# A change to a kernel

A Trainium2 kernel in raw Bass. Each change is traced through the code before it is run; then its result is given, and at the end why.

## The inputs

From the reference program:

~~~python
D_MODEL = 1024
BATCH = 1
SEQ = 256
DEPTH = 2
EPS = 1e-6
NEG_INF = -1e30
FORCE_SCORE = 1e9
HEAD_DIM = 64
ATT_SCALE = HEAD_DIM ** -0.5
NSA_HEADS = 8
NSA_KV_GROUPS = 2
NSA_HPG = NSA_HEADS // NSA_KV_GROUPS
CMP_LEN = 32
CMP_STRIDE = 16
CMP_HIDDEN = 2 * HEAD_DIM
SEL_LEN = 64
SEL_TOPN = 16
WINDOW = 512
NSA_QBLOCK = 64
SB_HEADS = 8
SB_QBLOCK = 128
NSA_Q_W = NSA_HEADS * HEAD_DIM
NSA_KV_W = NSA_KV_GROUPS * HEAD_DIM
NSA_GATE_W = 3 * NSA_HEADS
SB_W = SB_HEADS * HEAD_DIM
ATT_SPLIT_W = [NSA_Q_W] + [NSA_KV_W] * 6 + [NSA_GATE_W] + [SB_W] * 3
ATT_IN_W = sum(ATT_SPLIT_W)
ATT_OUT_W = NSA_Q_W + SB_W
HGRN_EXPAND = 128
HGRN_HEADS = D_MODEL // HGRN_EXPAND
HGRN_DK = HGRN_EXPAND
HGRN_W = HGRN_HEADS * HGRN_DK
HGRN_DV = D_MODEL // HGRN_HEADS
HGRN_CHUNK = 64
REC_IN_W = 2 * HGRN_W + 2 * HGRN_HEADS * HGRN_DV
MOE_GROUPS = 4
MOE_EPG = 8
MOE_EXPERTS = MOE_GROUPS * MOE_EPG
MOE_TOPK = 2
MOE_FF = 256
N_ATT = (DEPTH + 1) // 2
N_REC = DEPTH // 2
~~~

The reference program's inputs, by name, type and shape:

~~~text
x: float32 [1, 256, 1024]
norm_mix: float32 [2, 1024]
norm_ffn: float32 [2, 1024]
att_w_in: float32 [1, 1024, 2840]
att_w_out: float32 [1, 1024, 1024]
cmp_pe_k: float32 [1, 32, 64]
cmp_w1_k: float32 [1, 2048, 128]
cmp_w2_k: float32 [1, 128, 64]
cmp_pe_v: float32 [1, 32, 64]
cmp_w1_v: float32 [1, 2048, 128]
cmp_w2_v: float32 [1, 128, 64]
rec_w_in: float32 [1, 1024, 4096]
rec_lb_logits: float32 [2, 1024]
rec_gnorm: float32 [1, 128]
rec_w_out: float32 [1, 1024, 1024]
moe_w_grp: float32 [2, 1024, 4]
moe_b_grp: float32 [2, 4]
moe_w_exp: float32 [2, 1024, 32]
moe_b_exp: float32 [2, 32]
moe_w_gate: float32 [2, 32, 1024, 256]
moe_w_up: float32 [2, 32, 1024, 256]
moe_w_down: float32 [2, 32, 256, 1024]
final_norm: float32 [1024]
~~~

## The kernel

This version passes the check below. Parts that the changes do not touch are left out, as marked.

~~~python
from contextlib import ExitStack
import concourse.bass as bass
from concourse import mybir
F32 = mybir.dt.float32
F32R = mybir.dt.float32r
I32 = mybir.dt.int32
ALU = mybir.AluOpType
ACT = mybir.ActivationFunctionType
AX = mybir.AxisListType
P = 128
T = 256
TT = T // P
D = 1024
KD = D // P
# ... lines 15 to 17 left out
DH = 64
# ... lines 19 to 27 left out
GR, EPG = 4, 8
NE = GR * EPG
# ... lines 30 to 33 left out
NQ = NE // QE
# ... lines 35 to 77 left out
class Chain:
    def __init__(self, eng, semaphore, base=0):
        self.eng, self.semaphore, self.base, self.n = eng, semaphore, base, 0
    def __call__(self, ins):
        self.n += 1
        ins.then_inc(self.semaphore, 1)
# ... lines 84 to 106 left out
def hybrid_trunk(nc, x, norm_mix, norm_ffn, att_w_in, att_w_out, cmp_pe_k, cmp_w1_k, cmp_w2_k, cmp_pe_v,
                 cmp_w1_v, cmp_w2_v, rec_w_in, rec_lb_logits, rec_gnorm, rec_w_out, moe_w_grp, moe_b_grp,
                 moe_w_exp, moe_b_exp, moe_w_gate, moe_w_up, moe_w_down, final_norm, out):
    ctx = ExitStack()
    with ctx:
        address = {}
        def sb(name, shape, dt=F32):
            address[name] = (nc.sbuf_base + 31) // 32 * 32
            return ctx.enter_context(nc.sbuf_tensor(name, shape, dt))
# ... lines 116 to 121 left out
        ring = sb("ring", [P, NU, UW])
        h = sb("h", [P, TT, D])
        xg = sb("xg", [P, TT, D])
        xT = sb("xT", [P, KD, T])
        xg_parts = xg[:, :, :].rearrange("p t (k j) -> p t k j", k=KD)
        gain = sb("gain", [P, D])
        ident = sb("ident", [P, P])
        ones = sb("ones", [P, P])
        earlier = sb("earlier", [P, P])
        iota_slot = sb("iota_slot", [P, CAP])
        rank = sb("rank", [P, NE])
        iota_i = sb("iota_i", [P, NE], I32)
        norm_sum = sb("norm_sum", [P, 2 * NL + 1, TT])
        norm_part = sb("norm_part", [P, 2, TT, 4])
# ... lines 136 to 143 stand in the diff
        member = sb("member", [P, TT, NE])
        slot_of = sb("slot_of", [P, TT, NE])
        share = sb("share", [P, TT, NE])
        weight = sb("weight", [P, 2, TT])
        passes_f = sb("passes_f", [P, PASS_MAX])
        passes = [sb(f"passes{l}", [1, 1], I32) for l in range(NL)]
        lb_rows = sb("lb_rows", [P, P])[:, :]
        gnorm = sb("gnorm", [P, RV])[:, :]
        arena_t = sb("arena", [P, 19600])
# ... lines 153 to 158 stand in the diff
        qT = a(4, T)
        kv2 = a(2, NSA_G + 1, T)
        ksw = a(2, T)
        vsw = a(TT, 280)
        scores_at = a.at
        scores = a(2, HPG, T)
        probsT = a(2, TT, 512)
        cp = a(TT, NSA_H, 32)
        pcT = a(NSA_G, T)
        w2 = a(2, DH)
        pe_rows = a(2, P)
        causal = a(2, P)
        cmp_bias = a(2)
        cmp_x = a(2, 2 * NC)
# ... lines 173 to 212 left out
        states = [xT[:, 0:4, :].rearrange("p k t -> p (k t)"), xT[:, 4:8, :].rearrange("p k t -> p (k t)"),
# ... lines 214 to 226 left out
        x_hi = rounded("x_hi", [P, KD, T], "xT")
# ... lines 228 to 242 left out
        mix_lo = rounded("mix_lo", [P, 8, T], "xT")
        def quarter_hi(r):
            return w_hi[:, r % 4 // 2, :, r % 2 * P:(r % 2 + 1) * P]
        def quarter_lo(base, r):
            return w_lo[:, RING_SLOT[base + r // 4], :, r % 4 * P:(r % 4 + 1) * P]
        def quarter(base, r):
            return ring[:, RING_SLOT[base + r // 4], :]\
                .rearrange("p (k n) -> p k n", k=KD)[:, :, r % 4 * P:(r % 4 + 1) * P]
        def half_parts(base, m):
            return w_hi[:, m % 2], w_lo[:, RING_SLOT[base + m // 2], :, m % 2 * 256:(m % 2 + 1) * 256]
        def split_low(eng, base, r, stage):
            eng.wait_ge(s["w_high"], HIGH_BEFORE[stage] + r + 1)
            on_dve = stage == "kv" or stage == "rec" and r % 2 == 0
            eng.tensor_tensor(quarter_lo(base, r), quarter(base, r), quarter_hi(r).bitcast(F32), ALU.subtract)\
                .then_inc(s["w_low_dve" if on_dve else "w_low_pool"], 1)
# ... lines 258 to 263 stand in the diff
        hid_t = a(FF)
        hid = a(FF)
        hidT = a(KF, P)
        a.at = tail + RH * T
        square_moe = a(D)
        moe_end = a.at
        gatheredT = xT[:, 0:4, :].rearrange("p k t -> p (k t)").rearrange("p (k c) -> p k c", k=KD)
        y_rows = xT[:, 4:8, :].rearrange("p k t -> p (k t)")
        block = ctx.enter_context(nc.Block())
        def arrival(u, n=0):
            return s[f"unit{RING_SLOT[u]}_loaded"], 32 * (RING_LOADS[u] + n)
        def load(sp, dst, parts, arrived):
            for i, (part, src) in enumerate(parts):
                sp.dma_start(part(dst), src).then_inc(arrived if i < 2 else s["cmp_w1_rest"], 16)
# ... lines 278 to 358 left out
            for t in range(TT):
                sp.wait_ge(s["xg_done"], 2 * 2 * NL + t + 1)
                sp.dma_start(out[0, t * P:(t + 1) * P, :], xg[:, t, :]).then_inc(s["out_done"], 16)
            sp.wait_ge(s["out_done"], 16 * TT)
        @block.gpsimd
        def _(pool):
            link = Chain(pool, s["pool_chain"])
            def gain_load(v):
                src = [norm_mix[0], norm_ffn[0], norm_mix[1], norm_ffn[1], final_norm][v]
                if v:
                    pool.wait_ge(s["xg_done"], TT * v)
                pool.dma_start(gain[:, :], src.partition_broadcast(P)).then_inc(s["gain_loaded"], 16)
            def route_load(l):
                if l:
                    pool.wait_ge(s["route_used"], l)
                pool.dma_start(w_route[:, :, 0:GR], moe_w_grp[l].rearrange("(p k) n -> p k n", k=KD))\
# ... lines 375 to 383 stand in the diff
                               pattern=[[-1, P]], channel_multiplier=1).then_inc(s["ident_done"], 1)
            pool.memset(eps_col[:, :], EPS).then_inc(s["eps_done"], 1)
            pool.memset(kv2[:, :, NSA_G, :], 0.0).then_inc(s["kv2_zero"], 1)
            link(pool.memset(causal[:, :, :], 0.0))
            link(pool.affine_select(out=causal[:, 1, :], in_=causal[:, 1, :], compare_op=ALU.is_ge, fill=NEG,
                                    base=0, pattern=[[-1, P]], channel_multiplier=1))
            link(pool.memset(cmask[:, :, :], 0.0))
            link(pool.memset(cvis[:, :, :], 1.0))
            for dst, fill in ((cmask, NEG), (cvis, 0.0)):
                link(pool.affine_select(out=dst[:, :, :], in_=dst[:, :, :], compare_op=ALU.is_ge, fill=fill,
                                        base=1 - CMP_LEN, pattern=[[P, TT], [-CMP_STRIDE, NC]],
                                        channel_multiplier=1))
            link(pool.memset(later_all[:, :], -1.0))
            link(pool.affine_select(out=later_own[:, :], in_=later_all[:, :], compare_op=ALU.is_ge, fill=0.0,
                                    base=0, pattern=[[-1, P]], channel_multiplier=1))
            link(pool.memset(cp[:, :, :, :], 0.0))
            link(pool.memset(hv4[:, :, :, :], 0.0))
            link(pool.memset(ones[:, :], 1.0))
            link(pool.affine_select(out=earlier[:, :], in_=ones[:, :], compare_op=ALU.is_gt, fill=0.0, base=0,
                                    pattern=[[1, P]], channel_multiplier=-1))
            link(pool.iota(iota_i[:, :], pattern=[[1, NE]], base=0, channel_multiplier=0))
            link(pool.tensor_copy(rank[:, :], iota_i[:, :]))
            link(pool.tensor_scalar(iota_slot[:, :], rank[:, 0:CAP], 1.0, None, ALU.add))
            link(pool.tensor_scalar(rank[:, :], rank[:, :], 1.0 / 64, None, ALU.mult))
            link(pool.memset(before_query, 0.0))
            link(pool.affine_select(out=before_query, in_=before_query, compare_op=ALU.is_gt, fill=NEG, base=0,
                                    pattern=[[1, P]], channel_multiplier=-1))
            link(pool.tensor_copy(before_r[:, :], before_query))
            pool.tensor_copy(ident_r[:, :], ident[:, :]).then_inc(s["const_done"], 1)
            route_load(0)
            gain_load(1)
            for r in range(ATT_QUARTERS):
                split_low(pool, U_QB, r, "att")
            for r in range(MIX_QUARTERS):
                split_low(pool, U_WO, r, "mix0")
            gain_load(2)
            rlink = Chain(pool, s["pool_rec_chain"])
            pool.wait_ge(s["xg_done"], 3 * TT)
            rlink(pool.memset(reset, 1.0))
            pool.memset(reset.rearrange("p (c i) -> p c i", i=CH)[:, :, 0:1], 0.0).then_inc(s["rec_const"], 1)
            route_load(1)
            def left(hh):
                sl = slice(4 * hh, 4 * hh + 4)
                cum = rB[:, sl, :].rearrange("p h (c i) -> p (h c) i", i=CH)
                pool.wait_ge(s["rec_cum"], hh + 1)
                pool.tensor_tensor(rD[:, sl, :].rearrange("p h (c i) -> p (h c) i", i=CH),
                                   cum[:, :, CH - 1:CH].broadcast_to([P, 4 * NCH, CH]), cum, ALU.subtract)\
                    .then_inc(s["rec_left"], 1)
            def k_out(hh):
                sl = slice(4 * hh, 4 * hh + 4)
                pool.wait_ge(s["rec_exps"], 4 * hh + 4)
                pool.tensor_tensor(rD[:, sl, :], rD[:, sl, :], rA[:, sl, :], ALU.mult)\
                    .then_inc(s["rec_kout"], 1)
            def k_in(hh):
                sl = slice(4 * hh, 4 * hh + 4)
# ... lines 439 to 450 left out
                    k_in((m - 8) // 2)
            gain_load(3)
            pool.wait_ge(s["rec_kout"], 2)
            pool.wait_ge(s["rec_kin"], 2)
            pool.wait_ge(s["w_low_pool"], LOW_POOL["mix1"])
            aMv = aM.rearrange("p h t -> p (h t)").rearrange("p (g t) -> p g t", t=P)
            pool.memset(aMv[0:CH, :, CH:P], 0.0).then_inc(s["rec_zero"], 1)
            pool.memset(aMv[CH:P, :, 0:CH], 0.0).then_inc(s["rec_zero"], 1)
            pool.wait_ge(s["rec_zero"], 2)
            for b in range(4):
                pool.wait_ge(s["rec_a_copied"], 2 * b + 2)
                v = aMv[:, 4 * b:4 * b + 4, :]
                pool.affine_select(out=v, in_=v, compare_op=ALU.is_ge, fill=0.0, base=0,
                                   pattern=[[0, 4], [1, P]], channel_multiplier=-1)\
                    .then_inc(s["rec_a_masked"], 1)
# ... lines 466 to 472 stand in the diff
        @block.scalar
        def _(act):
            link = Chain(act, s["act_chain"])
            def norm(v, t, buf):
                if v == 0:
                    act.wait_ge(s[f"x_loaded{t}"], 16)
                    act.wait_ge(s["eps_done"], 1)
                else:
                    act.wait_ge(s["h_done"], H_NEEDED[v][t])
                link(act.activation(buf, h[:, t, :], ACT.Square, accum_out=norm_sum[:, v, t:t + 1]))
                rstd(v, t)
            def rstd(v, t):
                link(act.activation(norm_sum[:, v, t:t + 1], norm_sum[:, v, t:t + 1], ACT.Ln,
                                    bias=eps_col[:, 0:1], scale=1.0 / D))
                act.activation(norm_rstd[:, v, t:t + 1], norm_sum[:, v, t:t + 1], ACT.Exp, scale=-0.5)\
                    .then_inc(s["norm_rstd"], 1)
            def split_high(base, r, before=0):
                if r % 4 == 0:
                    act.wait_ge(*arrival(base + r // 4, before))
                act.activation(quarter_hi(r), quarter(base, r), ACT.Copy).then_inc(s["w_high"], 1)
            def split_mix(l, r, before):
                if r == 0:
                    act.wait_ge(*((s["rec_psum"], REC_QUARTERS) if l else (s["proj_psum"], 12)))
                if r >= 4:
                    act.wait_ge(s["mix_psum"], 8 * l + r // 2 * 2 - 2)
                split_high(BASE_REC + 8 if l else U_WO, r, before)
            def mix_and_norm(l, before):
                v = 2 * l + 1
                for m in range(4):
                    for r in (2 * m + 4, 2 * m + 5):
                        if r < MIX_QUARTERS:
                            split_mix(l, r, before)
                    for t in range(TT):
                        act.wait_ge(s["h_done"], 12 * l + 2 * m + t + 1)
                        link(act.activation(square_moe[:, 0:256], h[:, t, m * 256:(m + 1) * 256], ACT.Square,
                                            accum_out=norm_part[:, l, t, m:m + 1]))
                        if m == 3:
                            link(act.activation(square_moe[:, 0:4], norm_part[:, l, t, :], ACT.Copy,
                                                accum_out=norm_sum[:, v, t:t + 1]))
# ... lines 512 to 517 stand in the diff
                               bank(2 * t).rearrange("p (k t) -> p k t", k=4), ACT.Copy)\
                    .then_inc(s["xT_front"], 1)
            act.preload_act_table_set("natural_log_exp_and_others")
            act.dma_start(gain[:, :], norm_mix[0].partition_broadcast(P)).then_inc(s["gain_first"], 16)
            for i, pe in enumerate((cmp_pe_k, cmp_pe_v)):
                act.dma_start(pe_rows[0:LP, i, :], pe[0].rearrange("(j two) d -> j (two d)", two=2))\
                    .then_inc(s["cmp_small"], 16)
            for i, w in enumerate((cmp_w2_k, cmp_w2_v)):
                act.dma_start(w2[:, i, :], w[0]).then_inc(s["cmp_small"], 16)
            act.dma_start(lb_rows[0:2 * RH, :], rec_lb_logits.rearrange("l (h p) -> (l h) p", p=RK))\
                .then_inc(s["rec_small"], 16)
            act.dma_start(gnorm[:, :], rec_gnorm[0].partition_broadcast(P)).then_inc(s["rec_small"], 16)
            for t in range(TT):
                norm(0, t, square)
            for t in range(TT):
                xT_half(0, t)
            def proj(n):
                act.wait_ge(s["proj_psum"], n + 1)
                src = bank(n % 2)
                if n == 0:
                    act.activation(qT[:, 0:2, :], src.rearrange("p (a t) -> p a t", a=2), ACT.Copy,
                                   scale=DH ** -0.5).then_inc(s["proj_even"], 1)
                elif n == 2:
                    last = None
                    for kv in range(2):
                        for g in range(NSA_G):
                            part = bank(0)[g * DH:(g + 1) * DH, kv * T:(kv + 1) * T]
                            act.activation(kv2[0:DH, kv, g, :], part, ACT.Copy).then_inc(s["kv2_done"], 1)
                            last = act.activation(kv2[DH:P, kv, g, 0:T - 1], part[:, 1:T], ACT.Copy)
# ... lines 547 to 549 left out
                elif n == 4:
                    act.activation(vsw[:, 0, :], src[:, 0:280], ACT.Copy).then_inc(s["proj_even"], 1)
                elif n == 6:
                    act.activation(qbT[:, 0:2, :], src.rearrange("p (a t) -> p a t", a=2), ACT.Copy,
                                   scale=DH ** -0.5).then_inc(s["proj_even"], 1)
                elif n == 8:
                    act.activation(kbT[:, 0:2, :], src.rearrange("p (a t) -> p a t", a=2), ACT.Copy)\
                        .then_inc(s["proj_even"], 1)
                elif n == 10:
                    act.activation(vb[:, :, 0:256], src.rearrange("p (t n) -> p t n", t=TT), ACT.Copy)\
                        .then_inc(s["proj_even"], 1)
            def split_first(r):
                if r < 4:
                    if r == 0:
                        act.wait_ge(*arrival(U_Q))
                    act.activation(by_group(quarter_hi(r)), q_quarter(r), ACT.Copy).then_inc(s["w_high"], 1)
# ... lines 566 to 575 left out
            act.activation(wg_hi[:, :, :], wg, ACT.Copy).then_inc(s["w_high"], 1)
# ... lines 577 to 581 left out
            act.activation(kcT[0:DH, :], bank(5)[0:DH, 0:NC], ACT.Copy).then_inc(s["cmp_kv_done"], 1)
            act.activation(kcT[DH:P, :], bank(5)[0:DH, NC:2 * NC], ACT.Copy).then_inc(s["cmp_kv_done"], 1)
            act.activation(vc4, bank(5)[:, 64:192].rearrange("p (g d) -> p g d", g=2), ACT.Copy)\
# ... lines 585 to 603 left out
            for u in range(8):
# ... lines 605 to 613 left out
                if u == 0:
                    act.wait_ge(s["cmp_pT"], 1)
                    act.activation(pcT, bank(5).rearrange("p (g t) -> p g t", g=2), ACT.Copy)\
# ... lines 617 to 620 left out
                act.activation(probsT[:, u % 2, 0, :], bank(2), ACT.Copy).then_inc(s["nsa_pT_even"], 1)
# ... lines 622 to 631 left out
            for g in range(NSA_G):
                act.activation(mix_hi[:, 2 * g:2 * g + 2, :], bank(6 + g).rearrange("p (a t) -> p a t", a=2),
                               ACT.Copy).then_inc(s["oT_high"], 1)
# ... lines 635 to 643 left out
            def route(l):
                act.wait_ge(s["route_diff"], l + 1)
                for t in range(TT):
                    act.activation(route_t[:, 3, t, 0:GR], logit[:, t, 0:GR], ACT.Exp,
                                   bias=route_s[:, 0, t:t + 1], accum_out=route_s[:, 1, t:t + 1])\
                        .then_inc(s["route_exp"], 1)
                act.activation(route_s[:, 5, :], route_s[:, 4, :], ACT.Exp).then_inc(s["route_exp"], 1)
            def quad(l, n):
                act.wait_ge(s[f"gathered{l}"], 2 * n + 1)
                act.activation(gatheredT[:, 0:4, :], bank(0).rearrange("p (k c) -> p k c", k=4), ACT.Copy)\
# ... lines 654 to 661 left out
                act.activation(hidT, bank(4)[:, 0:FF].rearrange("p (j c) -> p j c", j=KF), ACT.Copy)\
                    .then_inc(s[f"hidT{l}"], 1)
                act.activation(shareT, bank(4)[:, FF:2 * FF].rearrange("p (t c) -> p t c", t=TT), ACT.Copy)\
                    .then_inc(s[f"shareT{l}"], 1)
                act.wait_ge(s[f"down{l}"], n + 1)
                act.activation(y_rows[:, 0:512], bank(5), ACT.Copy).then_inc(s[f"y_rows{l}"], 1)
            def experts(l):
                route(l)
# ... lines 670 to 690 left out
            for t in range(TT):
                split_rec(t)
                xT_half(2, t)
# ... lines 694 to 700 left out
            def log_f(hh):
                sl = slice(4 * hh, 4 * hh + 4)
# ... lines 703 to 705 left out
            def decay_exps(hh, first):
                sl = slice(4 * hh, 4 * hh + 4)
# ... lines 708 to 721 left out
            for m in range(16):
# ... lines 723 to 734 left out
                if 8 <= m < 12:
                    act.activation(rv[:, :, (m - 8) * 256:(m - 7) * 256],
                                   bank(m - 4).rearrange("p (t n) -> p t n", t=TT), ACT.Copy)\
# ... lines 738 to 744 left out
            for b in (0, 2):
                act.wait_ge(s["ko_psum"], b + 1)
                act.activation(koR[:, b // 2, (b % 2) * 512:(b % 2) * 512 + 512], bank(b), ACT.Copy)\
# ... lines 748 to 750 left out
            for b in range(4):
                act.wait_ge(s["a_psum"], b + 1)
                for lo in (0, CH):
                    act.activation(aMv[lo:lo + CH, 4 * b:4 * b + 4, lo:lo + CH],
                                   bank(4 + b)[lo:lo + CH, :].rearrange("p (g t) -> p g t", g=4)[:, :, lo:lo + CH],
                                   ACT.Copy).then_inc(s["rec_a_copied"], 1)
# ... lines 757 to 759 left out
            for t in range(TT):
                act.wait_ge(s["o_psum"], t + 1)
                o_ps = psum[:, 4 + 2 * t:6 + 2 * t, :].rearrange("p b n -> p (b n)")
                for hd in range(RH):
                    d = slice(hd * RV, (hd + 1) * RV)
# ... lines 765 to 771 left out
            for b in range(4):
                act.wait_ge(s["recT_psum"], b + 1)
                act.activation(mix_hi[:, 4 * (b % 2):4 * (b % 2) + 4, (b // 2) * P:(b // 2 + 1) * P],
                               bank(b).rearrange("p (k t) -> p k t", k=4), ACT.Copy).then_inc(s["recT_high"], 1)
# ... lines 776 to 780 left out
        def _(dve):
# ... lines 782 to 796 left out
            def xT_half(v, t):
                dve.wait_ge(s["xT_psum"], 4 * v + 2 * t + 2)
                dve.tensor_copy((x_hi if v in (0, 2) else xT)[:, 4:8, t * P:(t + 1) * P],
                                bank(2 * t + 1).rearrange("p (k t) -> p k t", k=4)).then_inc(s["xT_back"], 1)
            def x_low(v, t):
                dve.wait_ge(s["xT_front"], TT * v + t + 1)
                dve.wait_ge(s["xT_back"], TT * v + t + 1)
# ... lines 804 to 808 left out
            xT_half(0, 0)
            x_low(0, 0)
            xT_half(0, 1)
# ... lines 812 to 819 left out
            def proj(n):
# ... lines 821 to 823 left out
                if n in (1, 7):
                    dst = (qT if n == 1 else qbT)[:, 2:4, :]
                    ins = dve.tensor_scalar(dst, pair, DH ** -0.5, None, ALU.mult)
                elif n == 3:
                    ins = dve.tensor_copy(ksw, pair)
                elif n == 5:
                    ins = dve.tensor_copy(vsw[:, 1, :], src[:, 0:280])
                elif n == 9:
                    ins = dve.tensor_copy(kbT[:, 2:4, :], pair)
                else:
                    ins = dve.tensor_copy(vb[:, :, 256:512], src.rearrange("p (t n) -> p t n", t=TT))
                ins.then_inc(s["proj_odd"], 1)
# ... lines 836 to 849 left out
            for kv in range(2):
                link(dve.tensor_scalar(cmp_x[:, kv, :], hidden[:, kv, 0:NSA_G * NC],
                                       cmp_bias[:, kv:kv + 1], None, ALU.add))
            link(dve.tensor_tensor(cmp_g, cmp_x, cmp_x, ALU.mult))
            link(dve.tensor_scalar(cmp_g, cmp_g, GELU_B, 1.0, ALU.mult, ALU.add))
            dve.tensor_tensor(cmp_g, cmp_g, cmp_x, ALU.mult).then_inc(s["cmp_inner"], 1)
            dve.wait_ge(s["cmp_exp"], 1)
            link(dve.tensor_scalar(cmp_g, cmp_g, 1.0, None, ALU.add))
            link(dve.reciprocal(cmp_g, cmp_g))
            dve.wait_ge(s["const_done"], 1)
# ... lines 860 to 866 left out
            link(dve.tensor_scalar(gates, gates, 1.0, None, ALU.add))
            link(dve.reciprocal(gates, gates))
            dve.wait_ge(s["cmp_scores"], 1)
            for t in range(TT):
                for g in range(NSA_G):
                    c = t * HPG * NC
                    link(dve.tensor_tensor(cs[:, t, g * HPG:(g + 1) * HPG], bank(4 + g)[:, c:c + HPG * NC]
                                           .rearrange("p (h c) -> p h c", h=HPG),
                                           spread(cmask[:, t, :], 1, HPG), ALU.add))
# ... lines 876 to 879 left out
            def mask(u):
# ... lines 881 to 891 left out
                dve.tensor_tensor(v, src, m, ALU.add).then_inc(s["nsa_masked"], 1)
# ... lines 893 to 906 left out
            link(dve.tensor_reduce(cstat[:, 1, :], flat, AX.X, ALU.add))
# ... lines 908 to 933 left out
            for hd in range(SB_H):
# ... lines 935 to 937 left out
                dve.scalar_tensor_tensor(out=zt[:, hd % 3, :], in0=bank(SB_BANKS[hd % 4])[:, 0:384], scalar=0.0,
                                         in1=ztmp[:, hd % 3, :], op0=ALU.max, op1=ALU.add)\
                    .then_inc(s["sb_t"], 1)
                if hd in (2, 3):
                    g = hd - 2
                    dve.wait_ge(s["oT_high"], g + 1)
                    dve.wait_ge(s["proj_psum"], 12)
                    out_low(2 * g, 6 + g)
                if hd == 6:
                    sb_out(0)
            sb_out(1)
            def add_mix(l, banks):
                v = 2 * l + 1
                for m in range(4):
                    for t in range(TT):
                        c = slice(m * 256, (m + 1) * 256)
                        dve.wait_ge(s["mix_psum"], 8 * l + 2 * m + t + 1)
                        dve.tensor_tensor(h[:, t, c], bank(banks[m % 2 * 2 + t])[:, 0:256],
# ... lines 956 to 971 stand in the diff
                link(dve.tensor_tensor(t0[:, :, 0:GR], lg, spread(route_s[:, 0, :], 2, GR), ALU.add))
                link(dve.scalar_tensor_tensor(out=t0[:, :, 0:GR], in0=t0[:, :, 0:GR], scalar=0.0,
                                              in1=spread(rank[:, 0:GR], 1, TT), op0=ALU.is_lt, op1=ALU.add))
                link(dve.tensor_reduce(route_s[:, 2, :], t0[:, :, 0:GR], AX.X, ALU.min))
                link(dve.tensor_tensor(t1[:, :, 0:GR], spread(rank[:, 0:GR], 1, TT),
                                       spread(route_s[:, 2, :], 2, GR), ALU.not_equal))
                for t in range(TT):
                    link(dve.scalar_tensor_tensor(out=t0[:, t, :].rearrange("p (g e) -> p g e", g=GR),
                                                  in0=spread(t1[:, t, 0:GR], 2, EPG), scalar=NEG,
                                                  in1=le[:, t, :].rearrange("p (g e) -> p g e", g=GR),
                                                  op0=ALU.mult, op1=ALU.add))
                for k in range(2):
                    link(dve.tensor_reduce(route_s[:, 6 + k, :], t0, AX.X, ALU.max))
                    link(dve.tensor_tensor(t1, t0, spread(route_s[:, 6 + k, :], 2, NE), ALU.is_lt))
                    link(dve.tensor_tensor(t1, t1, spread(rank[:, :], 1, TT), ALU.add))
                    link(dve.tensor_reduce(route_s[:, 3, :], t1, AX.X, ALU.min))
                    link(dve.tensor_tensor(chosen[:, k], spread(rank[:, :], 1, TT),
                                           spread(route_s[:, 3, :], 2, NE), ALU.is_equal))
                    if k == 0:
                        link(dve.scalar_tensor_tensor(out=t0, in0=chosen[:, 0], scalar=3.0 * NEG, in1=t0,
                                                      op0=ALU.mult, op1=ALU.add))
                dve.tensor_tensor(route_s[:, 4, :], route_s[:, 7, :], route_s[:, 6, :], ALU.subtract)\
                    .then_inc(s["route_diff"], 1)
                dve.tensor_tensor(member[:, :, :], chosen[:, 0], chosen[:, 1], ALU.add)\
                    .then_inc(s["member_done"], 1)
                dve.wait_ge(s["route_exp"], 3 * (l + 1))
                link(dve.tensor_scalar(route_s[:, 10, :], route_s[:, 5, :], 1.0, None, ALU.add))
                link(dve.tensor_tensor(route_s[:, 11, :], route_s[:, 10, :], route_s[:, 1, :], ALU.mult))
                link(dve.reciprocal(weight[:, 0, :], route_s[:, 11, :]))
                link(dve.tensor_tensor(weight[:, 1, :], weight[:, 0, :], route_s[:, 5, :], ALU.mult))
                dve.wait_ge(s["slot_psum"], l + 1)
                dve.wait_ge(s["member_done"], l + 1)
                link(dve.scalar_tensor_tensor(out=slot_of[:, :, :],
                                              in0=bank(6)[:, 0:TT * NE].rearrange("p (t e) -> p t e", t=TT),
                                              scalar=1.0, in1=member[:, :, :], op0=ALU.add, op1=ALU.mult))
            def shares_and_rounds(l):
                link(dve.tensor_tensor(route_t[:, 1], chosen[:, 0], spread(weight[:, 0, :], 2, NE), ALU.mult))
                link(dve.tensor_tensor(share[:, :, :], chosen[:, 1], spread(weight[:, 1, :], 2, NE), ALU.mult))
                link(dve.tensor_tensor(share[:, :, :], share[:, :, :], route_t[:, 1], ALU.add))
                dve.wait_ge(s["total_psum"], l + 1)
                link(dve.tensor_reduce(route_s[:, 8, 0:1], bank(7)[:, 0:NE], AX.X, ALU.max))
# ... lines 1013 to 1015 left out
                link(dve.tensor_reduce(route_s[:, 9, 0:1], passes_f[:, 0:PASS_MAX - 1], AX.X, ALU.add))
# ... lines 1017 to 1021 left out
            def add_rows(l, m, done, first=False):
                if not first:
                    dve.wait_ge(s[f"added{l}"], 4 * m)
                for i, b in enumerate(COMBINE_BANKS):
# ... lines 1026 to 1028 left out
                    dve.tensor_tensor(v, bank(b), v, ALU.add).then_inc(done, 1)
            def quad(l, n, q):
                first = isinstance(n, int) and n == 0
                dve.tensor_tensor(slots, iota_slot[:, :].unsqueeze(1).unsqueeze(1).broadcast_to([P, TT, QE, CAP]),
                                  expert_columns(slot_of, q), ALU.is_equal).then_inc(s[f"slots{l}"], 1)
# ... lines 1034 to 1038 left out
                dve.wait_ge(s[f"slots{l}"], n + 1)
                dve.tensor_tensor(slots_share, slots, expert_columns(share, q), ALU.mult)\
# ... lines 1041 to 1049 left out
            def experts(l):
                route(l)
# ... lines 1052 to 1057 left out
                with dve.If(more > 0):
                    with dve.Fori(0, more) as r:
                        dve.tensor_scalar(slot_of[:, :, :], slot_of[:, :, :], -float(CAP), None, ALU.add)\
# ... lines 1061 to 1067 left out
                if l == 0:
                    xT_half(2, 0)
                    split_low(dve, BASE_REC, 0, "rec")
                    xT_half(2, 1)
# ... lines 1072 to 1082 left out
            link(dve.tensor_tensor(lbt[:, 2, :], lbt[:, 0, :], lbt[:, 1, :], ALU.add))
            link(dve.reciprocal(lbt[:, 3, :], lbt[:, 2, :]))
            link(dve.tensor_tensor(lbt[:, 0, :], lbt[:, 0, :], lbt[:, 3, :], ALU.mult))
            def key(m):
                v = rA[:, 2 * m:2 * m + 2, :]
                dve.wait_ge(s["rec_f"], m + 1)
                link(dve.tensor_scalar(v, v, 1.0, None, ALU.add))
# ... lines 1090 to 1092 left out
            def cumulate(hh):
                sl = slice(4 * hh, 4 * hh + 4)
                flat_cum = rB[:, sl, :].rearrange("p h t -> p (h t)")
                dve.wait_ge(s["rec_logf"], hh + 1)
                dve.tensor_tensor_scan(flat_cum, reset, rC[:, sl, :].rearrange("p h t -> p (h t)"), 0.0,
                                       ALU.mult, ALU.add).then_inc(s["rec_cum"], 1)
# ... lines 1099 to 1103 left out
            def queries(hh):
                sl = slice(4 * hh, 4 * hh + 4)
# ... lines 1106 to 1140 left out
            for c in range(NCH - 1):
# ... lines 1142 to 1145 left out
                else:
                    for hd in range(RH):
                        d = slice(hd * RV, (hd + 1) * RV)
                        dve.scalar_tensor_tensor(out=states[c][:, d], in0=states[c - 1][:, d],
                                                 scalar=decay[:, hd, c:c + 1], in1=kv[:, d],
                                                 op0=ALU.mult, op1=ALU.add).then_inc(s["state_done"], 1)
                dve.wait_ge(s["state_done"], RH * (c + 1))
            dve.wait_ge(s["a_psum"], 4)
            for t in range(TT):
                dve.wait_ge(s["o_rstd"], t + 1)
                o_ps = psum[:, 4 + 2 * t:6 + 2 * t, :].rearrange("p b n -> p (b n)")
                for hd in range(RH):
                    d = slice(hd * RV, (hd + 1) * RV)
                    ins = dve.scalar_tensor_tensor(out=o_rows[:, t, d], in0=o_ps[:, d],
                                                   scalar=ostat[:, 1, t * RH + hd:t * RH + hd + 1],
                                                   in1=e_gate[:, t, d], op0=ALU.mult, op1=ALU.mult)
                    ins.then_inc(s["o_done"], 1)
            for b in range(4):
                dve.wait_ge(s["recT_high"], b + 1)
                part = (slice(None), slice(4 * (b % 2), 4 * (b % 2) + 4), slice(b // 2 * P, (b // 2 + 1) * P))
# ... lines 1166 to 1170 left out
        def _(pe):
# ... lines 1172 to 1174 left out
            def transposes(v, t):
                for half in range(2):
                    pe.wait_ge(s["xg_done"], TT * v + t + 1)
                    for k in range(4):
                        last = pe.transpose(bank(2 * t + half)[:, k * P:(k + 1) * P], xg_parts[:, t, 4 * half + k, :],
                                            ident[:, :])
                    last.then_inc(s["xT_psum"], 1)
            def keep_clock(n, b):
                for _ in range(n):
                    pe.matmul(bank(b)[:, 0:P], ident[:, :], ident[:, :], start=True, stop=True)
            pe.wait_ge(s["ident_done"], 1)
            keep_clock(START, 7)
            for t in range(TT):
                transposes(0, t)
            pe.wait_ge(s["xT_front"], 2)
            pe.wait_ge(s["xT_back"], 2)
            def w_cols(r, n):
                return r[:, 0:KD * n].rearrange("p (k n) -> p k n", k=KD)
            def tile_T(dst, lhs):
                for k in range(KD):
                    last = pe.matmul(dst, lhs(k), xT[:, k, :], start=(k == 0), stop=(k == KD - 1))
                return last
            def tile_rows(dst, t, rhs):
                for k in range(KD):
                    last = pe.matmul(dst, xT[:, k, t * P:(t + 1) * P], rhs(k), start=(k == 0), stop=(k == KD - 1))
                return last
# ... lines 1201 to 1254 left out
            for i in range(2):
                last = pe.transpose(bank(5)[:, i * LP:(i + 1) * LP], pe_rows[0:LP, i, :], ident[0:LP, 0:LP])
# ... lines 1257 to 1306 left out
            def nsa_T(u):
# ... lines 1308 to 1312 left out
                for kb in range(u // 4 + 1):
                    for i in range(HPG):
                        last = pe.transpose(bank(2 + kb)[:, i * P:(i + 1) * P],
                                            scores[:, u % 2, i, kb * P:(kb + 1) * P], ident[:, :])
# ... lines 1317 to 1331 left out
            for u in range(8):
# ... lines 1333 to 1350 left out
                if u == 0:
                    pe.wait_ge(s["cmp_p_done"], 2)
                    for g in range(NSA_G):
                        for t in range(TT):
                            last = pe.transpose(bank(5)[:, g * T + t * P:g * T + (t + 1) * P],
                                                cp[:, t, g * HPG:(g + 1) * HPG, :].rearrange("p h c -> p (h c)"),
                                                ident[:, :])
# ... lines 1358 to 1406 left out
                if hd >= 1:
                    sb_pv(hd - 1)
            sb_pv(SB_H - 1)
            def mix(l, base, banks, tile_ready=None):
                for m in range(4):
                    pe.wait_ge(s["w_low_pool"], LOW_POOL[f"mix{l}"] + 2 * m + 2)
                    high, low = half_parts(base, m)
                    for t in range(TT):
                        if m == 0 and tile_ready:
                            tile_ready(t)
                        if m >= 2:
                            pe.wait_ge(s["h_done"], 12 * l + 2 * (m - 2) + t + 1)
                        three(bank(banks[m % 2 * 2 + t])[:, 0:256], None,
                              lambda j: mix_hi[:, j, t * P:(t + 1) * P], lambda j: mix_lo[:, j, t * P:(t + 1) * P],
# ... lines 1421 to 1439 stand in the diff
                pe.matmul(bank(6)[:, 0:2 * NE], earlier[:, :], both, start=True, stop=True, skip_group_check=True)
                pe.matmul(bank(6)[:, NE:2 * NE], ones[:, :], member[:, 0, :], start=False, stop=True,
                          skip_group_check=True).then_inc(s["slot_psum"], 1)
                pe.matmul(bank(7)[:, 0:NE], ones[:, :], member[:, 0, :], start=True, stop=False)
                pe.matmul(bank(7)[:, 0:NE], ones[:, :], member[:, 1, :], start=False, stop=True)\
                    .then_inc(s["total_psum"], 1)
            def combine(l, m):
                pe.wait_ge(s[f"shareT{l}"], m + 1)
                pe.wait_ge(s[f"y_rows{l}"], 2 * m + 2)
                for i, b in enumerate(COMBINE_BANKS):
                    t, half = divmod(i, 2)
                    pe.matmul(bank(b), shareT[:, t, :], y_rows[:, half * 512:(half + 1) * 512],
                              start=True, stop=True).then_inc(s[f"combined{l}"], 1)
            def quad(l, n, before):
                static = isinstance(n, int)
                pe.wait_ge(s[f"slots{l}"], n + 1)
                if not static:
                    pe.wait_ge(s[f"added{l}"], 4 * n - 4)
                for k in range(KD):
                    for t in range(TT):
                        last = pe.matmul(bank(k // 4)[:, k % 4 * P:(k % 4 + 1) * P], xg_parts[:, t, k, :],
                                         slots[:, t].rearrange("p e c -> p (e c)"), start=(t == 0), stop=(t == TT - 1))
# ... lines 1462 to 1489 left out
                for t in range(TT):
                    pe.transpose(bank(4)[:, FF + t * P:FF + (t + 1) * P],
                                 slots_share[:, t].rearrange("p e c -> p (e c)"), ident[:, :])
                pe.wait_ge(s[f"hid{l}"], 2 * n + 2)
                for j in range(KF):
                    last = pe.transpose(bank(4)[:, j * P:(j + 1) * P], hid[:, j::KF], ident[:, :])
# ... lines 1496 to 1510 left out
            def experts(l, before):
                route(l)
# ... lines 1513 to 1523 left out
                if l == 0:
                    keep_clock(NORM, 3)
# ... lines 1526 to 1530 left out
            pe.transpose(bank(7)[:, 0:2 * RH], lb_rows[0:2 * RH, :], ident[0:2 * RH, 0:2 * RH])\
                .then_inc(s["lb_psum"], 1)
            pe.wait_ge(s["xT_front"], 6)
            pe.wait_ge(s["xT_back"], 6)
# ... lines 1535 to 1566 left out
            for b in range(4):
                t, half = b // 2, b % 2
                for i in range(4):
                    last = pe.transpose(bank(b)[:, i * P:(i + 1) * P], rD[:, 4 * half + i, t * P:(t + 1) * P],
                                        ident[:, :])
# ... lines 1572 to 1582 left out
            def state(c):
# ... lines 1584 to 1587 left out
                for hd in range(RH):
                    d = slice(hd * P, (hd + 1) * P)
# ... lines 1590 to 1597 left out
            for t in range(TT):
                pe.wait_ge(s["rec_a_masked"], 4)
                acc = psum[:, 4 + 2 * t:6 + 2 * t, :].rearrange("p b n -> p (b n)")
                for hd in range(RH):
                    d = slice(hd * P, (hd + 1) * P)
                    pe.matmul(acc[:, d], aMv[:, t * RH + hd, :], rv[:, t, d], start=(hd % 4 == 0), stop=True,
                              skip_group_check=True)
                for c in (2 * t, 2 * t + 1):
# ... lines 1606 to 1608 left out
                    for hd in range(RH):
                        d = slice(hd * P, (hd + 1) * P)
# ... lines 1611 to 1615 left out
            for b in range(4):
                t, half = b // 2, b % 2
                pe.wait_ge(s["o_done"], 4 * b + 4)
                for i in range(4):
                    d = (4 * half + i) * P
                    last = pe.transpose(bank(b)[:, i * P:(i + 1) * P], o_rows[:, t, d:d + P], ident[:, :])
# ... lines 1622 to 1625 left out
_INS = ["x", "norm_mix", "norm_ffn", "att_w_in", "att_w_out", "cmp_pe_k", "cmp_w1_k", "cmp_w2_k", "cmp_pe_v",
        "cmp_w1_v", "cmp_w2_v", "rec_w_in", "rec_lb_logits", "rec_gnorm", "rec_w_out", "moe_w_grp", "moe_b_grp",
        "moe_w_exp", "moe_b_exp", "moe_w_gate", "moe_w_up", "moe_w_down", "final_norm"]
# ... lines 1629 to 1641 left out
~~~

## The check

Each version is built for the chip and then run in the instruction-level simulator with its race detector on. The run must end, and the outputs must be finite and agree with the reference within bounds. A version can fail by a data race, a semaphore race, a deadlock, NaN or inf, wrong values, a read of memory that it has not written, or a refusal by the build. The simulator fills memory that was never written with NaN and refuses most reads of bytes that still belong to an earlier tile.

## Change 1, to the kernel above

~~~diff
--- before.py
+++ after.py
@@ -136,8 +136,7 @@
         norm_rstd = sb("norm_rstd", [P, 2 * NL + 1, TT])
         eps_col = sb("eps_col", [P, 1])
         w_route = sb("w_route", [P, KD, GR + NE])
-        b_route = sb("b_route", [P, GR + NE])
-        logit = sb("logit", [P, TT, GR + NE])
+        b_route = sb("b_route", [P, 1])
         route_t = sb("route_t", [P, 4, TT, NE])
         route_s = sb("route_s", [P, 16, TT])
         chosen = sb("chosen", [P, 2, TT, NE])
@@ -153,6 +152,7 @@
         psum = ctx.enter_context(nc.psum_tensor("psum", [P, 8, 512], F32))
         def bank(b):
             return psum[:, b, :]
+        logit = bank(5)[:, 0:TT * (GR + NE)].rearrange("p (t n) -> p t n", t=TT)
         spare = arena_t[:, 0:SPARE * UW].rearrange("p (s w) -> p s w", s=SPARE)
         tail = SPARE * UW
         a = Arena(arena_t)
@@ -258,6 +258,7 @@
         a = Arena(arena_t)
         a.at = tail
         slots = a(TT, QE, CAP)
+        logit_rows = slots.rearrange("p t e c -> p (t e c)")
         slots_share = a(TT, QE, CAP)
         shareT = a(TT, P)
         egate = a(FF)
@@ -375,9 +376,9 @@
                     .then_inc(s["route_loaded"], 16)
                 pool.dma_start(w_route[:, :, GR:], moe_w_exp[l].rearrange("(p k) n -> p k n", k=KD))\
                     .then_inc(s["route_loaded"], 16)
-                pool.dma_start(b_route[:, 0:GR], moe_b_grp[l].partition_broadcast(P))\
+                pool.dma_start(b_route[0:GR, :], moe_b_grp[l].rearrange("(n one) -> n one", one=1))\
                     .then_inc(s["route_loaded"], 16)
-                pool.dma_start(b_route[:, GR:], moe_b_exp[l].partition_broadcast(P))\
+                pool.dma_start(b_route[GR:GR + NE, :], moe_b_exp[l].rearrange("(n one) -> n one", one=1))\
                     .then_inc(s["route_loaded"], 16)
             link(pool.memset(ident[:, :], 0.0))
             pool.affine_select(out=ident[:, :], in_=ident[:, :], compare_op=ALU.not_equal, fill=1.0, base=0,
@@ -466,7 +467,7 @@
             for r in range(MIX_QUARTERS):
                 split_low(pool, BASE_REC + 8, r, "mix1")
             gain_load(4)
-        START, ROUTE, NORM = 16, 18, 10
+        START, ROUTE, NORM = 16, 14, 10
         PROJ_AT = {0: 6, 2: 7, 3: 8, 4: 9, 5: 10, 6: 11}
         COMBINE_BANKS = (7, 2, 0, 1)
         H_NEEDED = [None, (7, 8), (10, 12), (19, 20), (22, 24)]
@@ -512,6 +513,9 @@
                             rstd(v, t)
                 for t in range(TT):
                     xT_half(v, t)
+                    act.wait_ge(s["route_psum"], TT * l + t + 1)
+                    act.activation(logit_rows[64:64 + GR + NE, t * P:(t + 1) * P],
+                                   bank(4)[64:64 + GR + NE, t * P:(t + 1) * P], ACT.Copy).then_inc(s["route_rows"], 1)
             def xT_half(v, t):
                 act.wait_ge(s["xT_psum"], 4 * v + 2 * t + 1)
                 act.activation((x_hi if v in (0, 2) else xT)[:, 0:4, t * P:(t + 1) * P],
@@ -956,16 +960,16 @@
                                           h[:, t, c], ALU.add).then_inc(s["h_done"], 1)
                         if m == 3 and t == 0:
                             norm(v, 0)
+                xT_half(v, 0)
                 norm(v, 1)
-                for t in range(TT):
-                    xT_half(v, t)
+                xT_half(v, 1)
             def route(l):
-                dve.wait_ge(s["route_psum"], l + 1)
                 dve.wait_ge(s["route_loaded"], 64 * (l + 1))
                 for t in range(TT):
-                    ins = dve.tensor_tensor(logit[:, t, :], bank(4 + t)[:, 0:GR + NE], b_route[:, :], ALU.add)
-                    ins.then_inc(s["route_logit"], 1)
-                dve.wait_ge(s["route_logit"], TT * (l + 1))
+                    dve.wait_ge(s["route_psum"], TT * l + t + 1)
+                    dve.tensor_scalar(logit_rows[0:GR + NE, t * P:(t + 1) * P], bank(4)[0:GR + NE, t * P:(t + 1) * P],
+                                      b_route[0:GR + NE, 0:1], None, ALU.add).then_inc(s["route_rows"], 1)
+                dve.wait_ge(s["route_logit"], l + 1)
                 lg, le = logit[:, :, 0:GR], logit[:, :, GR:]
                 t0, t1 = route_t[:, 0], route_t[:, 1]
                 link(dve.tensor_reduce(route_s[:, 0, :], lg, AX.X, ALU.max, negate=True))
@@ -1421,19 +1425,27 @@
                               lambda j: high[:, j, :], lambda j: low[:, j, :], True).then_inc(s["mix_psum"], 1)
                     if m % 2:
                         free_units(1)
+                pe.wait_ge(s["route_loaded"], 64 * (l + 1))
                 for t in range(TT):
                     transposes(2 * l + 1, t)
+                    pe.wait_ge(s["xT_front"], TT * (2 * l + 1) + t + 1)
+                    pe.wait_ge(s["xT_back"], TT * (2 * l + 1) + t + 1)
+                    for k in range(KD):
+                        last = pe.matmul(bank(4)[k % 2 * 64:k % 2 * 64 + GR + NE, t * P:(t + 1) * P], w_route[:, k, :],
+                                         xT[:, k, t * P:(t + 1) * P], start=(k < 2), stop=(k >= KD - 2))
+                    last.then_inc(s["route_psum"], 1)
             pe.wait_ge(s["oT_high"], 2)
             pe.wait_ge(s["oT_low"], 4)
             pe.wait_ge(s["sb_a"], SB_H)
             mix(0, U_WO, (0, 1, 4, 5))
             def route(l):
-                pe.wait_ge(s["route_loaded"], 64 * (l + 1))
+                pe.wait_ge(s["route_rows"], 2 * TT * (l + 1))
                 for t in range(TT):
-                    pe.wait_ge(s["xT_front"], TT * (2 * l + 1) + t + 1)
-                    pe.wait_ge(s["xT_back"], TT * (2 * l + 1) + t + 1)
-                    last = tile_rows(bank(4 + t)[:, 0:GR + NE], t, lambda k: w_route[:, k, :])
-                last.then_inc(s["route_psum"], 1)
+                    for i in range(2):
+                        p = slice(64 * i, 64 * i + GR + NE)
+                        last = pe.matmul(logit[:, t, :], logit_rows[p, t * P:(t + 1) * P], ident[p, p],
+                                         start=(i == 0), stop=(i == 1))
+                last.then_inc(s["route_logit"], 1)
                 keep_clock(ROUTE, 3)
                 pe.wait_ge(s["member_done"], l + 1)
                 both = member[:, :, :].rearrange("p t e -> p (t e)")
~~~

### Trace

1. The hunks in order.
   - `b_route` becomes `[P, 1]`; the SBUF `logit` is dropped.
   - `logit` becomes a view of PSUM bank 5, columns 0:72.
   - `logit_rows` is a flat view of `slots`, at arena offset `tail`.
   - The Pool bias DMAs now write partitions 0:4 and 4:36 of `b_route`.
   - `ROUTE` goes from 18 to 14.
   - ACT, after each `xT_half(v, t)`, waits `route_psum` and copies bank 4 partitions 64:100 into `logit_rows`, raising `route_rows`.
   - DVE moves `xT_half(v, 0)` ahead of `norm(v, 1)`. Its `route` copies bank 4 partitions 0:36 plus bias, then waits `route_logit`.
   - PE does the router matmuls inside `mix`, transposed, into bank 4. Its `route` sums the two halves into bank 5 through `ident`.

2. Bias load. Each DMA adds 16 to `route_loaded`, four per layer, so 64*(l+1) still means all have landed. Partitions 0:4 and 4:36 cover exactly `b_route[0:GR + NE, 0:1]`. The order group-then-expert matches the `w_route` columns 0:4 and 4:36. DVE waits `64 * (l + 1)` before use. The SBUF change is a reduction, so space is no issue.

3. Router matmul shapes. For k = 0, `w_route[:, 0, :]` is the stationary [128, 36], moving is `xT` [128, 128], and the output is bank 4 partitions 0:36, columns t*128 on. k = 1 goes to partitions 64:100; k = 6 and 7 are last on each half. Does a start on one half wipe the other? The Trainium skill's PSUM page says a starting matmul clears the bits of the whole bank, but only in the quadrants it writes: 0 and 1 for k = 0, 2 and 3 for k = 1. The halves are disjoint, so k = 2 to 7 accumulate. At t = 1 the starts clear bits for t = 0's columns, but that group is finished and its data stays. Values are right.

4. Could the new cross-waits form a cycle? Take l = 0, v = 1, t = 0.
   - DVE issues `norm(v, 0)` inside the m = 3 loop, adds t = 1, then waits in `xT_half(1, 0)` for `xT_psum`.
   - PE transposes tile 0 on `xg_done` 3, needing nothing of tile 1.
   - ACT passes its last `h_done` wait, raised by the add before DVE's wait, then does `rstd(v, 1)` and `xT_half(1, 0)`.
   - PE sees `xT_front` 3 and `xT_back` 3, runs eight matmuls, and `route_psum` becomes 1.
   - ACT copies rows for t = 0 and goes to `xT_half(1, 1)`.
   - DVE runs `norm(1, 1)`, giving `xg_done` 4; PE transposes tile 1, and both halves follow.
   The last event is `route_psum` 2. `route_rows` receives two ACT and two DVE increments, 4 = `2 * TT * 1`. For l = 1 the counts are 4 and 8. The PE wait on `route_loaded` is met by DMAs issued on Pool before the `mix` low splits that PE already needed. No cycle appears.

5. Who held `logit_rows` bytes before? It begins at `tail`. `square_moe` sits at `tail + RH * T`, so the copies of 256 columns do not reach it. The first row write on either engine follows `route_psum`, which is raised by a PE matmul issued after every `mix` matmul, and matmuls complete in program order. Any mix operand at `tail` has been consumed. The later overwrite as `slots` is on DVE after `route_logit`, hence after PE read the rows. Some of the layout lines are left out; nothing printed contradicts this.

6. Bank 4 before the router matmul. `mix` used banks (0, 1, 4, 5); m = 3 puts t = 0 in bank 4. DVE's add of that tile precedes `norm(v, 0)` and therefore `xg_done`, which PE awaited. Bank 5's m = 3 tile is added before `xT_half(v, 0)`. Both are free when rewritten.

7. Bank 4 between t = 0 and t = 1: what keeps PE's second write off the reads of the first? ACT's copy for t = 0 stands before `xT_half(v, 1)` on ACT. PE's t = 1 matmuls wait `xT_front` to `TT * v + 2`, raised by that later ACT instruction on a strict FIFO queue. The ACT read is therefore covered.

8. The same question for DVE. Its program order is `xT_half(v, 0)`, `norm(v, 1)`, `xT_half(v, 1)`, and only then `route(l)`, whose first PSUM access is `bank(4)[0:GR + NE, 0:128]` after `route_psum >= TT * l + 1`. PE waits `xT_back >= TT * v + 2`, raised by `xT_half(v, 1)`, which comes before this read. PE waits for nothing later from DVE; `route_rows` is awaited only in `route`, after both tiles. With l = 0: DVE passes `route_psum >= 1`, true long since, and reads partitions 0:36, quadrants 0 and 1, columns 0:128. PE, released at about the same moment, runs k = 0, 2, 4, 6 into `bank(4)[0:36, 128:256]`, also quadrants 0 and 1. No wait separates them in either direction: DVE needs `route_psum` 2 only for its second copy. The columns are disjoint, but the PSUM page states that a TensorE write and a VectorE read of one bank and quadrant collide even at disjoint columns. This is an unordered bank conflict, and it repeats at l = 1.

9. ACT and DVE together on bank 4 for t = 1: ACT takes quadrants 2 and 3, DVE 0 and 1. Separate quadrants may be read together, and `route_psum` 2 covers PE's writes.

10. The combine matmuls. `logit_rows[0:36]` with `ident[0:36, 0:36]`, then `[64:100]` with `ident[64:100, 64:100]`, give [128, 36] sums in bank 5. Operand starts 0 and 64 agree between both sides. These are two row tiles writing bank 5 back to back with no wait; the PSUM page lists different row tiles in one bank and quadrant as a collision too. That is a second, later exposure of the same kind, though whether the run reports it is less clear.

11. Reads of PSUM `logit`. Each DVE instruction takes one PSUM tensor (`lg` or `le`), the other operands being SBUF. ACT's `Exp` waits `route_diff`, after DVE's last read of `logit`. These are legal and ordered.

12. Weighing. Values, counts, shapes and initialisation hold up. The first fault met is the DVE read of bank 4 for tile 0 against PE's tile 1 writes in step 8; no semaphore orders it on any schedule. Step 10 comes afterwards. The forecast is a race by PSUM bank conflict; the remaining doubt is whether disjoint columns are judged per bank.

Verdict before the run: it fails with a data race (chance of passing: 22 in 100).

### Result

The version failed with a data race.

~~~text
PsumBankConflict: PSUM bank conflict (core 0): PE WRITE(psum) and the earlier DVE READ(psum) both use PSUM bank 4, partitions 0-31, and nothing orders them: the earlier instruction is DVE instruction #118 and engine PE is only synchronized with DVE instructions through #117.
Prior Instruction I-1824 : DVE TensorScalarPtr wait:S[route_psum]>=1 out=[dt.float32@arena_set+16384:[[19600, 36], [1, 128]]] in=[dt.float32@psum_set+2048:[[4096, 36], [1, 128]], dt.float32@b_route_set:[[1, 36], [1, 1]]] op0=AluOpType.add reverse0=False op1=AluOpType.bypass reverse1=False apply_transpose=False is_tensor_scalar_addr=False is_scalar_tensor_tensor=False is_tensor_tensor_scan=False negate_second_output=False  update:S[route_rows]++1
Current Instruction I-3787 :  PE Matmult wait:S[xT_back]>=4 out=[dt.float32@psum_set+2176:[[4096, 36], [1, 128]]] in=[dt.float32@xT_set+128:[[2048, 128], [1, 128]], dt.float32@w_route_set:[[288, 128], [1, 36]]] start_tensor_calc=True stop_tensor_calc=False tile_size=(128, 64) tile_position=(0, 0) 
~~~

## Trying a fix

Step 8: DVE #118 (I-1824, bank 4, columns 0:128) is unordered before PE's I-3787, tile 1 at `psum_set+2176`; PE knows DVE only through #117. Giving tile 1 bank 5 separates them. Step 10's row tiles sharing bank 5 also need completion waits.

~~~diff
--- before.py
+++ after.py
@@ -516,5 +516,5 @@
                     act.wait_ge(s["route_psum"], TT * l + t + 1)
                     act.activation(logit_rows[64:64 + GR + NE, t * P:(t + 1) * P],
-                                   bank(4)[64:64 + GR + NE, t * P:(t + 1) * P], ACT.Copy).then_inc(s["route_rows"], 1)
+                                   bank(4 + t)[64:64 + GR + NE, t * P:(t + 1) * P], ACT.Copy).then_inc(s["route_rows"], 1)
             def xT_half(v, t):
                 act.wait_ge(s["xT_psum"], 4 * v + 2 * t + 1)
@@ -968,7 +968,7 @@
                 for t in range(TT):
                     dve.wait_ge(s["route_psum"], TT * l + t + 1)
-                    dve.tensor_scalar(logit_rows[0:GR + NE, t * P:(t + 1) * P], bank(4)[0:GR + NE, t * P:(t + 1) * P],
+                    dve.tensor_scalar(logit_rows[0:GR + NE, t * P:(t + 1) * P], bank(4 + t)[0:GR + NE, t * P:(t + 1) * P],
                                       b_route[0:GR + NE, 0:1], None, ALU.add).then_inc(s["route_rows"], 1)
-                dve.wait_ge(s["route_logit"], l + 1)
+                dve.wait_ge(s["route_logit"], 2 * TT * (l + 1))
                 lg, le = logit[:, :, 0:GR], logit[:, :, GR:]
                 t0, t1 = route_t[:, 0], route_t[:, 1]
@@ -1432,5 +1432,5 @@
                     pe.wait_ge(s["xT_back"], TT * (2 * l + 1) + t + 1)
                     for k in range(KD):
-                        last = pe.matmul(bank(4)[k % 2 * 64:k % 2 * 64 + GR + NE, t * P:(t + 1) * P], w_route[:, k, :],
+                        last = pe.matmul(bank(4 + t)[k % 2 * 64:k % 2 * 64 + GR + NE, t * P:(t + 1) * P], w_route[:, k, :],
                                          xT[:, k, t * P:(t + 1) * P], start=(k < 2), stop=(k >= KD - 2))
                     last.then_inc(s["route_psum"], 1)
@@ -1444,7 +1444,7 @@
                     for i in range(2):
                         p = slice(64 * i, 64 * i + GR + NE)
-                        last = pe.matmul(logit[:, t, :], logit_rows[p, t * P:(t + 1) * P], ident[p, p],
-                                         start=(i == 0), stop=(i == 1))
-                last.then_inc(s["route_logit"], 1)
+                        pe.wait_ge(s["route_logit"], 2 * TT * l + 2 * t + i)
+                        pe.matmul(logit[:, t, :], logit_rows[p, t * P:(t + 1) * P], ident[p, p],
+                                  start=(i == 0), stop=(i == 1)).then_inc(s["route_logit"], 1)
                 keep_clock(ROUTE, 3)
                 pe.wait_ge(s["member_done"], l + 1)
~~~

Tile 1 now writes bank 5 after its mix result was added, while DVE may still read bank 4. `route_rows` keeps both banks' reads ahead of the logit sums. Each sum waits for the preceding one, and `route_logit` reaches 4 and 8, matching DVE's new wait. No storage is added. Left-out arena aliases and the layer-1 mix banks remain the main risk, so a pass is likely but not certain. Chance of passing: 77 in 100.

The patched version passed the check.

The run confirms that with bank 5 for tile 1 the checker finds no conflict; the patched version was not run on a chip. The patch cures the fault and keeps the whole change. The `route_logit` waits answer step 10, not the reported conflict, and no run tested them alone. Moving DVE's tile 0 read ahead of `xT_half(v, 1)` would also have ordered the pair.

## Why change 1 failed

The deciding rule, in the message and the Trainium skill's PSUM page, is that a TensorE write and a VectorE read may not meet in one bank and quadrant, disjoint columns included.

Before the change each tile had its own `bank(4 + t)`, and DVE read neither until `route_psum` reached `l + 1`, raised after the last router matmul.

A chip could be harmed too: the page measures `PSUM_COLLISION` and mostly wrong data for colliding readers. PE is released once `xT_half(v, 1)` has completed on both DVE and ACT, and DVE's read comes right after its own, so overlap is likely, but it was not run on a chip.

The trace in hindsight. The forecast was right, and step 8 decided it. The result settles the doubt in step 12: disjoint columns are judged per bank. It does not settle step 10, since the failing run stopped earlier. By the PSUM page two row tiles writing bank 5 are a real hazard; the patched version makes each half sum wait for the one before, but no run showed whether the check would have reported the pair. Step 5 rests partly on left-out layout lines, step 4 on the left-out DVE `norm`, and step 6 on left-out `mix` banks for l = 1.

To carry over. When a write is moved ahead into a bank and quadrant that another engine still has to read, find the exact increment that releases the write and check that the read is ordered before it, or give the write another bank or quadrant. Disjoint columns of one bank and quadrant do not keep two engines apart.
